# A change to a kernel

A Trainium2 kernel in raw Bass for eight cores. Each change is traced through the code before it is run; then its result is given, and at the end why.

## The inputs

From the reference program:

~~~python
D_MODEL = 1024
BATCH = 8
SEQ = 2048
DEPTH = 2
DEC_BATCH = 128
DEC_SEQ = 1
PAST_LEN = 16384
N_META = 16
POOL_WIDTH = D_MODEL // 2
POOL_WINDOWS = (2, 4, 8, 16)
POOL_GROUPS = len(POOL_WINDOWS)
POOL_GROUP_IN = POOL_WIDTH // POOL_GROUPS
POOL_GROUP_OUT = D_MODEL // POOL_GROUPS
POOL_HIST = max(POOL_WINDOWS) - 1
SSM_WIDTH = D_MODEL // 2
SSM_GROUP_CH = 16
SSM_GROUPS = SSM_WIDTH // SSM_GROUP_CH
SSM_STATE = 64
D_FF = 2816
CONV_W = 3
RMS_EPS = 1e-6
DT_MIN = 1e-3
DT_MAX = 1e-1
IN_COLS = POOL_WIDTH + SSM_WIDTH + 2 * D_MODEL
def setup_inputs(seed: int = 0) -> dict:
    key = jax.random.key(seed)
    ks = jax.random.split(key, 32)
    f32 = jnp.float32
    nrm = lambda k, shape, s: jax.random.normal(k, shape, f32) * s
    n_idx = jnp.arange(SSM_STATE, dtype=f32)
    return {
        "x_prompt": nrm(ks[0], (BATCH, SEQ, D_MODEL), 1.0),
        "x_sample": nrm(ks[1], (DEC_BATCH, DEC_SEQ, D_MODEL), 1.0),
        "state_pool": nrm(ks[2], (DEPTH, DEC_BATCH, POOL_HIST, POOL_WIDTH), 1.0),
        "state_ssm_re": nrm(ks[3], (DEPTH, DEC_BATCH, SSM_GROUPS, SSM_STATE), 0.5),
        "state_ssm_im": nrm(ks[4], (DEPTH, DEC_BATCH, SSM_GROUPS, SSM_STATE), 0.5),
        "state_conv": nrm(ks[5], (DEPTH, DEC_BATCH, CONV_W - 1, D_FF), 1.0),
        "meta_tokens": nrm(ks[6], (N_META, D_MODEL), 1.0),
        "norm1_g": 1.0 + nrm(ks[7], (DEPTH, D_MODEL), 0.01),
        "w_in": nrm(ks[8], (DEPTH, D_MODEL, IN_COLS), D_MODEL ** -0.5),
        "pool_w": nrm(ks[9], (DEPTH, POOL_GROUPS, POOL_GROUP_IN, POOL_GROUP_OUT), POOL_GROUP_IN ** -0.5),
        "pool_scale": 1.0 + nrm(ks[10], (DEPTH, D_MODEL), 0.1),
        "ssm_A_re": -0.5 + nrm(ks[11], (DEPTH, SSM_GROUPS, SSM_STATE), 0.01),
        "ssm_A_im": math.pi * n_idx + nrm(ks[12], (DEPTH, SSM_GROUPS, SSM_STATE), 0.01),
        "ssm_log_dt": jax.random.uniform(ks[13], (DEPTH, SSM_GROUPS), f32,
                                         math.log(DT_MIN), math.log(DT_MAX)),
        "ssm_B_re": nrm(ks[14], (DEPTH, SSM_GROUPS, SSM_STATE, SSM_GROUP_CH), SSM_GROUP_CH ** -0.5),
        "ssm_B_im": nrm(ks[15], (DEPTH, SSM_GROUPS, SSM_STATE, SSM_GROUP_CH), SSM_GROUP_CH ** -0.5),
        "ssm_C_re": nrm(ks[16], (DEPTH, SSM_GROUPS, SSM_GROUP_CH, SSM_STATE), SSM_STATE ** -0.5),
        "ssm_C_im": nrm(ks[17], (DEPTH, SSM_GROUPS, SSM_GROUP_CH, SSM_STATE), SSM_STATE ** -0.5),
        "ssm_D": nrm(ks[18], (DEPTH, SSM_WIDTH), 1.0),
        "w_glu": nrm(ks[19], (DEPTH, SSM_WIDTH, 2 * D_MODEL), SSM_WIDTH ** -0.5),
        "w_out": nrm(ks[20], (DEPTH, D_MODEL, D_MODEL), D_MODEL ** -0.5),
        "norm2_g": 1.0 + nrm(ks[21], (DEPTH, D_MODEL), 0.01),
        "w_up": nrm(ks[22], (DEPTH, D_MODEL, 2 * D_FF), D_MODEL ** -0.5),
        "conv_w": nrm(ks[23], (DEPTH, CONV_W, D_FF), CONV_W ** -0.5),
        "conv_b": nrm(ks[24], (DEPTH, D_FF), 0.02),
        "w_down": nrm(ks[25], (DEPTH, D_FF, D_MODEL), D_FF ** -0.5),
        "norm_f_g": 1.0 + nrm(ks[26], (D_MODEL,), 0.01),
    }
~~~

## The kernel

This version passes the check below. Parts that the changes do not touch are left out, as marked.

~~~python
import numpy as np
from contextlib import ExitStack
import concourse.bass as bass
import concourse.mybir as mybir
from concourse.bass_utils import run_bass_kernel_spmd
F32 = mybir.dt.float32
BF16 = mybir.dt.bfloat16
I32 = mybir.dt.int32
ALU = mybir.AluOpType
AF = mybir.ActivationFunctionType
AX = mybir.AxisListType
NCORES = 8
D = 1024
KT = 8
L = 2
DFF = 2816
FT = 22
# ... lines 18 to 20 left out
NSM = 16
NTOK = NPR + NSM
NBLK = 3
NU = NBLK * L
CH = 86
TBP = CH * 8
TWO_PI = float(2.0 * np.pi)
NK = 19
KLIST = [0, 1, 2, 3, 4, 5, 6, 7, 8, -8, -7, 7, 6, 5, 4, 3, 2, 1, 0]
V_N1, V_N2, V_NF, V_PSC, V_SSD, V_CW, V_CB, V_END = 0, 16, 32, 40, 56, 64, 196, 240
NTM = TBP + NSM
CB = CH + NSM
WT = 4 + 8 + 4 + FT
# ... lines 34 to 38 left out
        self.cur = self.base
        self.off = {}
# ... lines 41 to 45 left out
    def new(self, name, shape, dt=F32):
        self.off[name] = self.cur
        self.cur += self.size(shape, dt)
        assert self.cur <= self.top, ("SBUF overflow", name, self.cur, self.top)
        return self.nc.alloc_sbuf_tensor_at(name, shape, dt, offset=self.off[name])
    def at(self, name, shape, dt, off):
        end = off + self.size(shape, dt)
        assert end <= self.top, ("SBUF overflow", name, end, self.top)
        self.off[name] = off
        return self.nc.alloc_sbuf_tensor_at(name, shape, dt, offset=off), end
# ... lines 56 to 58 left out
def tokens(b):
    return TBP + (NSM if b == NBLK - 1 else 0)
def build_program():
    nc = bass.Bass("TRN2", target_bir_lowering=False)
    def dram_in(n, s):
        return nc.dram_tensor(n, list(s), F32, kind="ExternalInput").ap()
# ... lines 65 to 76 stand in the diff
    ssmC_d = dram_in("ssmC", [128, L, 2, 16, 16])
    stp_d = dram_in("stp", [128, L, 4, 16, 15])
    sth_d = dram_in("sth", [128, L, 2, 16, 16])
    stc_d = dram_in("stc", [128, L, FT, 16, 2])
    sp_raw = dram_in("sp_raw", [L, 16, 15, 512])
# ... lines 82 to 93 left out
    o_cp = dram_out("o_cp", [128, L, FT, 2])
    o_csn = dram_out("o_csn", [128, L, FT, 16])
    o_csh = dram_out("o_csh", [L, 16, 1, DFF])
    scr1 = nc.dram_tensor("scr1", [512, 8, 102], BF16, kind="Internal").ap()
# ... lines 98 to 104 stand in the diff
    maskt = A.new("maskt", [128, 128])
    invc = A.new("invc", [128, 4, 16])
# ... lines 107 to 113 left out
    sml = [A.new("sml%d" % l, [128, 7, 16]) for l in range(L)]
    Hend = A.new("Hend", [128, L, 2, 16])
# ... lines 116 to 122 stand in the diff
    upT = A.new("upT", [128, 4, 16 + NTM], BF16)
    dT = A.new("dT", [128, 4, NTM], BF16)
# ... lines 125 to 132 left out
    Hp = A.new("Hp", [128, 2, 2, 16, CB], BF16)
    gy = A.new("gy", [128, 4, NTM], BF16)
    sg = [A.new("sg%d" % i, [128, 3, NTM // 2]) for i in range(2)]
    usn = A.new("usn", [128, 4, 16])
    wG = [A.new("wG%d" % i, [128, 4, 256], BF16) for i in range(2)]
    wP = A.new("wP", [128, 4, 256], BF16)
# ... lines 139 to 148 left out
    Y8, o_ = A.at("Y8", [128, 32, CB], BF16, A.off["Gt"])
    ysT, o_ = A.at("ysT", [128, 4, 8, CB], BF16, o_)
    sq, _ = A.at("sq", [128, KT, NTM], BF16, A.off["Gt"])
    rt, _ = A.at("rt", [128, NTM], F32, A.off["T1"])
# ... lines 153 to 163 stand in the diff
    stcs, cur = A.at("stcs", [128, FT, 16, 2], F32, cur)
    yT, _ = A.at("yT", [128, KT, NTM], F32, zone)
    sA, sB, sC = [], [], []
    cur = zone
    for l in range(L):
        t, cur = A.at("sA%d" % l, [128, 3, 16], F32, cur)
        sA.append(t)
        t, cur = A.at("sB%d" % l, [128, 2, 16, 16], F32, cur)
        sB.append(t)
        t, cur = A.at("sC%d" % l, [128, 2, 16, 16], F32, cur)
        sC.append(t)
    kk, cur = A.at("kk", [128, 16, NK], F32, cur)
    cc, cur = A.at("cc", [128, 16, CH], F32, cur)
    t16 = []
    for i in range(12):
        t, cur = A.at("t16_%d" % i, [128, 16], F32, cur)
        t16.append(t)
    pk = []
    for i in range(6):
        t, cur = A.at("pk%d" % i, [128, 16, NK], F32, cur)
        pk.append(t)
    pki, cur = A.at("pki", [128, 16, NK], I32, cur)
    PWr, cur = A.at("PWr", [128, 16, NK], F32, cur)
    PWi, cur = A.at("PWi", [128, 16, NK], F32, cur)
    bbr, cur = A.at("bbr", [128, 16, 16], F32, cur)
    bbi, cur = A.at("bbi", [128, 16, 16], F32, cur)
    BTr, cur = A.at("BTr", [128, 16, 128], F32, cur)
    BTi, cur = A.at("BTi", [128, 16, 128], F32, cur)
    Ccr, cur = A.at("Ccr", [128, 16, 128], F32, cur)
    Cci, cur = A.at("Cci", [128, 16, 128], F32, cur)
    RCr, cur = A.at("RCr", [128, 16, 128], F32, cur)
    RCn = Ccr
    Z1, cur = A.at("Z1", [128, 16, 128], F32, cur)
    Z2, cur = A.at("Z2", [128, 16, 128], F32, cur)
# ... lines 198 to 205 left out
    def V(c0):
        return vecs[:, c0:c0 + 1]
    es = ExitStack()
    def sem(n):
        return es.enter_context(nc.semaphore(n))
    s_const = sem("const_landed")
    s_setl = [sem("ssm_in_landed%d" % l) for l in range(L)]
    s_kc = sem("kvec_cvec_landed")
    s_x = sem("x_landed")
# ... lines 215 to 221 stand in the diff
    s_wp = sem("wP_landed")
    s_wd = [sem("wD_landed%d" % i) for i in range(2)]
# ... lines 224 to 226 left out
    s_ysl = [sem("ysT_landed%d" % t) for t in range(4)]
    s_h0 = sem("h0s_landed")
# ... lines 229 to 234 stand in the diff
    s_sa = sem("setup_act")
    s_ptp = sem("pe_toep")
# ... lines 237 to 244 left out
    s_hT = sem("dve_hT")
# ... lines 246 to 263 left out
    s_sg = sem("act_sg")
    s_mz = sem("dve_merge_psum")
    s_mg = sem("dve_mg")
# ... lines 267 to 275 stand in the diff
    s_af = sem("dve_aff")
    s_pd = sem("pe_down")
# ... lines 278 to 287 left out
    def w_done(i):
# ... lines 289 to 291 left out
        if k < 12:
            return s_pm, 80 * u + 10 * (k - 3)
# ... lines 294 to 305 stand in the diff
        e.dma_start(out=vecs[:], in_=vecs_d).then_inc(s_const, 16)
        e.dma_start(out=ident[:], in_=ident_d).then_inc(s_const, 16)
# ... lines 308 to 315 left out
        for m in range(KT):
            e.dma_start(out=xT[:, m, 0:TBP], in_=x_tT[m * 128:(m + 1) * 128, 0:TBP]).then_inc(s_x, 16)
        n_out = 0
        for l in range(L):
            e.dma_start(out=o_psh[l], in_=sp_raw[l, :, 1:15, :]).then_inc(s_out, 16)
            e.dma_start(out=o_csh[l], in_=sc_raw[l, :, 1:2, :]).then_inc(s_out, 16)
# ... lines 322 to 325 left out
        for b in range(NBLK):
            last = b == NBLK - 1
            cb = CB if last else CH
            for l in range(L):
                u = L * b + l
                for t in range(4):
# ... lines 332 to 334 left out
                    e.dma_start(out=scr1[t * 128:(t + 1) * 128, :, 0:cb], in_=usT[:, t, :, 0:cb]).then_inc(s_scr1, 16)
                    n_s1 += 16
                    e.wait_ge(s_scr1, n_s1)
                    for s in range(8):
                        e.dma_start(out=U8[16 * s:16 * s + 16, 8 * t:8 * t + 8, 0:cb],
                                    in_=v1[:, 8 * t:8 * t + 8, s, 0:cb]).then_inc(s_u8[t], 16)
                if last:
# ... lines 342 to 344 left out
                    e.dma_start(out=o_hp[:, l], in_=Hend[:, l]).then_inc(s_out, 16)
# ... lines 346 to 349 left out
                    for g in range(4):
                        e.wait_ge(s_uh, 4 * l + g + 1)
                        e.dma_start(out=o_pp[:, l, g, :], in_=uhist[:, l, g, 1:16]).then_inc(s_out, 16)
# ... lines 353 to 357 left out
                for j in range(8):
                    e.dma_start(out=v2[:, :, j, 0:cb], in_=Y8[16 * j:16 * j + 16, :, 0:cb]).then_inc(s_scr2, 16)
                e.wait_ge(s_scr2, 128 * (u + 1))
                for t in range(4):
                    e.dma_start(out=ysT[:, t, :, 0:cb], in_=scr2[t * 128:(t + 1) * 128, :, 0:cb]).then_inc(s_ysl[t], 16)
# ... lines 363 to 374 stand in the diff
                    if m % 2:
                        e.wait_ge(s_ya, 4 * b + m // 2 + 1)
                    else:
                        e.wait_ge(s_yd, 4 * b + m // 2 + 1)
                    e.dma_start(out=xT[:, m, 0:nt2],
                                in_=x_tT[m * 128:(m + 1) * 128, (b + 1) * TBP:(b + 1) * TBP + nt2]).then_inc(s_x, 16)
            nt = tokens(b)
            for m in range(KT):
                e.wait_ge(s_yf, 8 * b + m + 1)
                e.dma_start(out=y_allT[m * 128:(m + 1) * 128, b * TBP:b * TBP + nt], in_=ysg[m % 2][:, 0:nt]).then_inc(s_y[m % 2], 16)
# ... lines 385 to 434 stand in the diff
                if k == 16:
                    e.wait_ge(s_fence, phase_ffn(u))
# ... lines 437 to 444 left out
    def pe_program(e):
        freed = [None] * 8
        at = [0]
        def bank(s, n):
            i = at[0] % 8
            at[0] += 1
            if freed[i] is not None:
                e.wait_ge(*freed[i])
            freed[i] = (s, n)
            return banks[i]
        for l in range(L):
            e.wait_ge(s_sa, 10 * l + 10)
            e.wait_ge(s_sd, 7 * l + 7)
            for q in range(8):
                pt = bank(s_tp, 8 * l + q + 1)
# ... lines 460 to 467 left out
            for ri in range(2):
                for q in range(4):
                    pt = bank(s_bin, 8 * l + 4 * ri + q + 1)
# ... lines 471 to 473 left out
        def stats(r, hv):
            for hi, (c0, n) in enumerate(hv):
                pt = bank(s_rt, 2 * r + hi + 1)
# ... lines 477 to 481 left out
        for b in range(NBLK):
            last = b == NBLK - 1
            cb = CB if last else CH
            hv = halves(tokens(b))
            for l in range(L):
                u = L * b + l
                q1, q2 = 2 * u, 2 * u + 1
                stats(norm_r(b, l, 0), hv)
# ... lines 490 to 496 stand in the diff
                            pt = bank(s_us if cg < 2 else s_up, 8 * u + z + 1)
# ... lines 498 to 504 stand in the diff
                    pt = bank(s_bx, 8 * u + q + 1)
                    pv = pt[:, 0:4 * cb].rearrange("p (a r c) -> p a r c", a=2, r=2)
# ... lines 507 to 514 left out
                for q in range(8):
                    pt = bank(s_y8, 8 * u + q + 1)
# ... lines 517 to 519 left out
                    for gg in range(4):
# ... lines 521 to 524 left out
                        e.matmul(o, lhsT=Cout[l][:, gp, 0, :], rhs=Hp[:, par, 0, gp, 0:cb], start=False, stop=False)
                        ins = e.matmul(o, lhsT=Cout[l][:, gp, 1, :], rhs=Hp[:, par, 1, gp, 0:cb], start=False, stop=True)
                    ins.then_inc(s_pt, 1)
                e.wait_ge(s_wp, 16 * (u + 1))
# ... lines 529 to 546 stand in the diff
                        e.matmul(p_yp[:, 0:n], lhsT=wP[:, m // 2, (m % 2) * 128:(m % 2) * 128 + 128], rhs=dT[:, m // 2, sl],
                                 start=True, stop=True).then_inc(s_pm, 1)
                        p_z1 = bank(s_mz, 2 * z + 2)
# ... lines 550 to 553 left out
                        p_z2 = bank(s_sg, 3 * z + 3)
                        for k in range(4):
                            ins = e.matmul(p_z2[:, 0:n], lhsT=gt[:, k, 128:256], rhs=gy[:, k, sl], start=k == 0, stop=k == 3)
                        ins.then_inc(s_pm, 1)
# ... lines 558 to 564 stand in the diff
                        for k in range(KT):
                            ins = e.matmul(pt[:, 0:n], lhsT=wt[:, k, (m % 2) * 128:(m % 2) * 128 + 128], rhs=mg[:, k, c0:c0 + n],
                                           start=k == 0, stop=k == KT - 1)
                        ins.then_inc(s_po, 1)
                stats(norm_r(b, l, 1), hv)
# ... lines 570 to 587 stand in the diff
                    e.wait_ge(s_wd[m % 2], 64 * u + 16 * (m // 2 + 1))
                    for hi, (c0, n) in enumerate(hv):
# ... lines 590 to 596 stand in the diff
    def act_program(e):
        for l in range(L):
# ... lines 599 to 604 left out
            e.activation(out=pk[3][:], in_=pk[2][:], func=AF.Sin, scale=TWO_PI).then_inc(s_sa, 1)
            e.wait_ge(s_sd, d0 + 3)
            e.activation(out=pk[4][:], in_=pk[5][:], func=AF.Sin, scale=TWO_PI).then_inc(s_sa, 1)
            e.wait_ge(s_sd, d0 + 4)
            e.activation(out=Ei[l][:], in_=Ei[l][:], func=AF.Sin, scale=TWO_PI).then_inc(s_sa, 1)
            e.wait_ge(s_sd, d0 + 5)
            e.activation(out=Er[l][:], in_=Er[l][:], func=AF.Sin, scale=TWO_PI).then_inc(s_sa, 1)
            e.wait_ge(s_sd, d0 + 6)
            e.copy(out=Cout[l][:, :, 0, :], in_=Ccr[:]).then_inc(s_sa, 1)
            e.wait_ge(s_sd, d0 + 7)
            e.copy(out=RCbr[0:64, :, 0, :], in_=RCr[0:64])
            e.copy(out=RCbr[64:128, :, 1, :], in_=RCr[64:128]).then_inc(s_sa, 1)
            e.copy(out=BTrb[:], in_=BTr[:]).then_inc(s_sa, 1)
            e.copy(out=BTib[:], in_=BTi[:]).then_inc(s_sa, 1)
# ... lines 619 to 624 left out
        at = [16 * L]
        def bank(n=1):
            i = at[0] % 8
            at[0] += n
            return banks[i]
# ... lines 630 to 640 left out
        for b in range(NBLK):
            last = b == NBLK - 1
            cb = CB if last else CH
            nt = tokens(b)
            hv = halves(nt)
            for l in range(L):
                u = L * b + l
                e.wait_ge(s_fence, phase_mix(u))
                if l == 0:
                    e.wait_ge(s_x, 128 * (b + 1))
                    e.wait_ge(s_init, 6)
                squares(norm_r(b, l, 0), hv, xT)
                roots(norm_r(b, l, 0), hv)
                for t in range(4):
                    for hi, (c0, n) in enumerate(hv):
                        pt = bank()
                        e.wait_ge(s_pu, 16 * u + 2 * t + hi + 1)
                        npr = n - NSM if (last and hi == 1) else n
# ... lines 659 to 665 left out
                e.copy(out=Rt[:], in_=sml[l][:, 0, :].unsqueeze(2).to_broadcast([128, 16, CH])).then_inc(s_ac, 1)
# ... lines 667 to 671 left out
                e.memzero(Hp[:]).then_inc(s_hz, 1)
                for q in range(8):
                    pt = bank()
# ... lines 675 to 677 left out
                    e.copy(out=Y8[:, 4 * q:4 * q + 4, 0:cb], in_=pt[:].rearrange("p (g c) -> p g c", g=4)[:, :, 0:cb]).then_inc(s_y8, 1)
# ... lines 679 to 687 left out
                for m in range(KT):
                    for hi, (c0, n) in enumerate(hv):
                        z = 16 * u + 2 * m + hi
                        if m >= 1:
# ... lines 692 to 727 stand in the diff
                e.copy(out=yT[:, m, 0:nt], in_=xT[:, m, 0:nt]).then_inc(s_ya, 1)
            r = 5 * b + 4
# ... lines 730 to 734 left out
    def dve_program(e):
        chain = [0]
        def tick():
            chain[0] += 1
            return chain[0]
        def tt(out, a, c, op):
            return e.tensor_tensor(out=out, in0=a, in1=c, op=op)
        e.memset(ones[:], 1.0).then_inc(s_init, 1)
# ... lines 743 to 751 stand in the diff
            sm = sml[l]
            dt_, lrd, lid = t16[0], t16[1], t16[2]
# ... lines 754 to 774 left out
            e.tensor_scalar(out=pk[4][:], in0=pk[1][:], scalar1=0.25, scalar2=None, op0=ALU.add).then_inc(s_dc, 1)
# ... lines 776 to 911 left out
        at = [16 * L]
        def bank(n=1):
            i = at[0] % 8
            at[0] += n
            return banks[i]
# ... lines 917 to 924 left out
        def norm(r, gcol, hv):
            squares(r, hv, xT)
            bank(2)
# ... lines 928 to 934 stand in the diff
            cb = CB if last else CH
            nt = tokens(b)
            hv = halves(nt)
            for l in range(L):
# ... lines 939 to 947 left out
                for g in range(4):
                    for hi, (c0, n) in enumerate(hv):
                        pt = bank()
                        e.wait_ge(s_pu, 16 * u + 8 + 2 * g + hi + 1)
                        e.tensor_copy(out=upT[:, g, 16 + c0:16 + c0 + n], in_=pt[:, 0:n]).then_inc(s_up, 1)
# ... lines 953 to 965 left out
                tt(hinit[:, 1, :], za, zb, ALU.add).then_inc(s_dc, 1)
# ... lines 967 to 1062 left out
                for g in range(4):
# ... lines 1064 to 1069 left out
                    for st in range(g + 1):
                        sh = 1 << st
                        dst = sc[st % 2]
                        tt(dst[:, lo + sh:16 + TBP], src[:, lo + sh:16 + TBP], src[:, lo:16 + TBP - sh], ALU.add).then_inc(s_dc, 1)
# ... lines 1074 to 1076 left out
                    e.tensor_copy(out=uhist[:, l, g, :], in_=ext[:, TBP:TBP + 16]).then_inc(s_uh if last else s_dc, 1)
# ... lines 1078 to 1088 left out
                    if last:
                        us = upT[:, g, 16 + TBP:16 + TBP + NSM]
                        e.wait_ge(s_hst, 16 * (l + 1))
                        e.tensor_reduce(out=hsum[:, g, :], in_=hsT[:, g, :, 15 - (w - 1):15], axis=AX.X, op=ALU.add).then_inc(s_dc, 1)
                        e.wait_ge(s_dc, tick())
                        tt(hsum[:, g, :], hsum[:, g, :], us, ALU.add).then_inc(s_dc, 1)
# ... lines 1095 to 1101 left out
                for t in range(4):
                    e.wait_ge(s_ysl[t], 16 * (u + 1))
                    e.scalar_tensor_tensor(out=ysT[:, t, :, 0:cb], in0=usT[:, t, :, 0:cb], scalar=V(V_SSD + l * 4 + t),
                                           in1=ysT[:, t, :, 0:cb], op0=ALU.mult, op1=ALU.add).then_inc(s_yst, 1)
                for m in range(KT):
                    for hi, (c0, n) in enumerate(hv):
                        z = 16 * u + 2 * m + hi
                        g0, g1, g2 = sg[hi][:, 0, 0:n], sg[hi][:, 1, 0:n], sg[hi][:, 2, 0:n]
                        bank(2)
                        p_yp, p_z1 = bank(), bank()
# ... lines 1112 to 1168 stand in the diff
                        z = 16 * u + 2 * m + hi + 1
# ... lines 1170 to 1177 stand in the diff
                e.tensor_copy(out=yT[:, m, 0:nt], in_=xT[:, m, 0:nt]).then_inc(s_yd, 1)
            r = 5 * b + 4
            e.wait_ge(s_ya, 4 * b + 4)
            squares(r, hv, yT)
# ... lines 1182 to 1202 left out
def _host_layouts(inp):
# ... lines 1204 to 1209 left out
    vecs = np.zeros((128, V_END), f32)
# ... lines 1211 to 1233 left out
    c["kvec"] = np.ascontiguousarray(np.broadcast_to(np.asarray(KLIST, f32)[None, None, :], (128, 16, NK)))
    c["cvec"] = np.ascontiguousarray(np.broadcast_to(np.arange(CH, dtype=f32)[None, None, :], (128, 16, CH)))
    invc = np.zeros((128, 4, 16), f32)
    for g in range(4):
# ... lines 1238 to 1249 stand in the diff
    st_pool = np.asarray(inp["state_pool"], f32)
    st_re = np.asarray(inp["state_ssm_re"], f32)
    st_im = np.asarray(inp["state_ssm_im"], f32)
    st_conv = np.asarray(inp["state_conv"], f32)
# ... lines 1254 to 1301 left out
    return tuple(np.ascontiguousarray(o, dtype=f32) for o in outs)
~~~

## The check

Each version is built for the chip and then run in the instruction-level simulator with its race detector on. The run must end, and the outputs must be finite and agree with the reference within bounds. A version can fail by a data race, a semaphore race, a deadlock, NaN or inf, wrong values, a read of memory that it has not written, or a refusal by the build. The simulator fills memory that was never written with NaN and refuses most reads of bytes that still belong to an earlier tile.

## Change 1, to the kernel above

~~~diff
--- before.py
+++ after.py
@@ -65,12 +65,10 @@
     def dram_out(n, s):
         return nc.dram_tensor(n, list(s), F32, kind="ExternalOutput").ap()
     x_tT = dram_in("x_tT", [D, NTOK])
-    w_in = dram_in("w_in", [L, D, 3072])
-    pool_w = dram_in("pool_w", [L, 4, 128, 256])
-    w_glu = dram_in("w_glu", [L, 512, 2048])
-    w_out = dram_in("w_out", [L, D, D])
-    w_up = dram_in("w_up", [L, D, 2 * DFF])
-    w_down = dram_in("w_down", [L, DFF, D])
+    w_tiles = dram_in("w_tiles", [L, WT, 128, KT, 256])
+    pool_w = dram_in("pool_w", [L, 128, 4, 256])
+    glu_tiles = dram_in("glu_tiles", [L, KT, 128, 4, 256])
+    down_tiles = dram_in("down_tiles", [L, KT, 128, FT, 128])
     vecs_d = dram_in("vecs", [128, V_END])
     ssmA_d = dram_in("ssmA", [128, L, 3, 16])
     ssmB_d = dram_in("ssmB", [128, L, 2, 16, 16])
@@ -98,7 +96,8 @@
     scr2 = nc.dram_tensor("scr2", [512, 8, 102], BF16, kind="Internal").ap()
     A = Alloc(nc)
     xT = A.new("xT", [128, KT, NTM])
-    hT = A.new("hT", [128, KT, NTM], BF16)
+    hT = A.new("hT", [128, KT, 2 + NTM], BF16)
+    htail = A.new("htail", [128, L, KT, 2], BF16)
     rstd = A.new("rstd", [128, NTM])
     vecs = A.new("vecs", [128, V_END])
     ident = A.new("ident", [128, 128])
@@ -116,7 +115,7 @@
     hinit = A.new("hinit", [128, 2, 16])
     tini = A.new("tini", [128, 2, 16])
     uhist = A.new("uhist", [128, L, 4, 16])
-    ghist = A.new("ghist", [128, L, FT, 2])
+    psc2 = A.new("psc2", [128, 16])
     fpad = A.new("fpad", [128, 1])
     wW = [A.new("wW%d" % i, [128, KT, 256], BF16) for i in range(3)]
     zone = A.cur
@@ -153,11 +152,15 @@
     mg, o_ = A.at("mg", [128, KT, NTM], BF16, A.off["usT"])
     assert o_ <= A.off["Gt"]
     a_ff, cur = A.at("a_ff", [128, FT, NTM], BF16, zone)
-    gS, cbf, gcb, vS, wD = [], [], [], [], []
-    for part, name, cols in ((gS, "gS", 2 + NTM), (cbf, "cb", NTM), (gcb, "gc", NTM), (vS, "vS", NTM)):
-        for i in range(2):
-            t, cur = A.at(name + str(i), [128, cols], F32, cur)
-            part.append(t)
+    cbf, gcb, wD = [], [], []
+    for i in range(4):
+        t, cur = A.at("cb%d" % i, [128, NTM // 2], F32, cur)
+        cbf.append(t)
+    for i in range(4):
+        t, cur = A.at("gc%d" % i, [128, NTM // 2], F32, cur)
+        gcb.append(t)
+    gsn, cur = A.at("gsn", [128, FT, 2 + NSM], F32, cur)
+    cur = max(cur, A.off["Hp"])
     for i in range(2):
         t, cur = A.at("wD%d" % i, [128, FT, 128], BF16, cur)
         wD.append(t)
@@ -215,7 +218,7 @@
     s_out = sem("out_stored")
     s_ohs = sem("hs_new_stored")
     s_psn = sem("usn_stored")
-    s_csn = [sem("g_sample_stored%d" % i) for i in range(2)]
+    s_csn = sem("gsn_stored")
     s_y = [sem("y_stored%d" % i) for i in range(2)]
     s_w = [sem("wW_landed%d" % i) for i in range(3)]
     s_wg = [sem("wG_landed%d" % i) for i in range(2)]
@@ -229,6 +232,7 @@
     s_hst = sem("hsT_landed")
     s_stc = sem("stcs_landed")
     s_init = sem("dve_init")
+    s_psc = sem("dve_psc2")
     s_dc = sem("dve_chain")
     s_ac = sem("act_chain")
     s_sd = sem("setup_dve")
@@ -267,9 +271,8 @@
     s_po = sem("pe_out")
     s_xo = sem("dve_x_out")
     s_pg = sem("pe_up")
-    s_gh = sem("dve_ghist_in")
-    s_g = sem("act_g_out")
-    s_v = sem("act_v_out")
+    s_hh = sem("dve_h_halo")
+    s_g = sem("act_gsn")
     s_cb = sem("act_cb")
     s_cc = sem("dve_conv")
     s_gc = sem("act_gelu")
@@ -294,12 +297,6 @@
         if k < 16:
             return s_po, 16 * u + 4 * (k - 11)
         return s_pg, 4 * FT * u + 4 * (k - 15)
-    w_landed = []
-    total = [0, 0, 0]
-    for i in range(NU * WT):
-        k = i % WT
-        total[i % 3] += 32 if (4 <= k < 12 or k >= 16) else 16
-        w_landed.append(total[i % 3])
     def norm_r(b, l, second):
         return 5 * b + 2 * l + second
     def sp_program(e):
@@ -363,12 +360,9 @@
                 if last:
                     e.wait_ge(s_fence, phase_mix(u) + 1)
                     e.dma_start(out=stcs[:], in_=stc_d[:, l]).then_inc(s_stc, 16)
-                    for j in range(FT):
-                        e.wait_ge(s_cc, FT * u + j + 1)
-                        e.wait_ge(s_g, 2 * (FT * u + j + 1))
-                        e.dma_start(out=o_csn[:, l, j, :], in_=gS[j % 2][:, 2 + TBP:2 + TBP + NSM]).then_inc(s_csn[j % 2], 16)
-                        e.dma_start(out=o_cp[:, l, j, :], in_=ghist[:, l, j, :]).then_inc(s_out, 16)
-                        n_out += 16
+                    e.wait_ge(s_g, FT * (l + 1))
+                    e.dma_start(out=o_csn[:, l], in_=gsn[:, :, 2:2 + NSM]).then_inc(s_csn, 16)
+                    e.dma_start(out=o_cp[:, l], in_=gsn[:, :, 0:2]).then_inc(s_csn, 16)
             if not last:
                 nt2 = tokens(b + 1)
                 for m in range(KT):
@@ -385,50 +379,29 @@
         e.wait_ge(s_out, n_out)
         e.wait_ge(s_ohs, 16 * L)
         e.wait_ge(s_psn, 64 * L)
-        for i in range(2):
-            e.wait_ge(s_csn[i], 16 * L * FT // 2)
+        e.wait_ge(s_csn, 32 * L)
         e.wait_ge(s_y[0], 64 * NBLK)
         e.wait_ge(s_y[1], 64 * NBLK)
     def pool_program(e):
         def load_w(i):
             u, k = divmod(i, WT)
-            l = u % L
             if i >= 3:
                 e.wait_ge(*w_done(i - 3))
-            t, s = wW[i % 3], s_w[i % 3]
-            vin = w_in[l].rearrange("(kt p) c -> p kt c", p=128)
-            if k < 4:
-                c0 = (2, 3, 0, 1)[k] * 256
-                e.dma_start(out=t[:], in_=vin[:, :, c0:c0 + 256]).then_inc(s, 16)
-            elif k < 12:
-                m = k - 4
-                e.dma_start(out=t[:, :, 0:128], in_=vin[:, :, 1024 + m * 128:1152 + m * 128]).then_inc(s, 16)
-                e.dma_start(out=t[:, :, 128:256], in_=vin[:, :, 2048 + m * 128:2176 + m * 128]).then_inc(s, 16)
-            elif k < 16:
-                m = 2 * (k - 12)
-                e.dma_start(out=t[:], in_=w_out[l].rearrange("(kt p) c -> p kt c", p=128)[:, :, m * 128:m * 128 + 256]).then_inc(s, 16)
-            else:
-                j = k - 16
-                vup = w_up[l].rearrange("(kt p) c -> p kt c", p=128)
-                e.dma_start(out=t[:, :, 0:128], in_=vup[:, :, j * 128:(j + 1) * 128]).then_inc(s, 16)
-                e.dma_start(out=t[:, :, 128:256], in_=vup[:, :, DFF + j * 128:DFF + (j + 1) * 128]).then_inc(s, 16)
+            e.dma_start(out=wW[i % 3][:], in_=w_tiles[u % L, k]).then_inc(s_w[i % 3], 16)
         def load_g(u, m):
             if m >= 2:
                 e.wait_ge(s_pm, 80 * u + 10 * (m - 1))
-            v = w_glu[u % L].rearrange("(kt p) c -> p kt c", p=128)
-            e.dma_start(out=wG[m % 2][:, :, 0:128], in_=v[:, :, m * 128:(m + 1) * 128]).then_inc(s_wg[m % 2], 16)
-            e.dma_start(out=wG[m % 2][:, :, 128:256], in_=v[:, :, 1024 + m * 128:1152 + m * 128]).then_inc(s_wg[m % 2], 16)
+            e.dma_start(out=wG[m % 2][:], in_=glu_tiles[u % L, m]).then_inc(s_wg[m % 2], 16)
         def load_d(u, m):
             if m >= 2:
                 e.wait_ge(s_pd, 16 * u + 2 * (m - 1))
-            v = w_down[u % L].rearrange("(kt p) c -> p kt c", p=128)
-            e.dma_start(out=wD[m % 2][:], in_=v[:, :, m * 128:(m + 1) * 128]).then_inc(s_wd[m % 2], 16)
+            e.dma_start(out=wD[m % 2][:], in_=down_tiles[u % L, m]).then_inc(s_wd[m % 2], 16)
         for i in range(3):
             load_w(i)
         for u in range(NU):
             i0 = u * WT
             e.wait_ge(s_fence, phase_mix(u))
-            e.dma_start(out=wP[:], in_=pool_w[u % L].rearrange("g p c -> p g c")).then_inc(s_wp, 16)
+            e.dma_start(out=wP[:], in_=pool_w[u % L]).then_inc(s_wp, 16)
             load_g(u, 0)
             load_g(u, 1)
             for k in range(WT):
@@ -490,7 +463,7 @@
                 for cg in range(4):
                     i = u * WT + cg
                     wt = wW[i % 3]
-                    e.wait_ge(s_w[i % 3], w_landed[i])
+                    e.wait_ge(s_w[i % 3], 16 * (i // 3 + 1))
                     for ci in range(2):
                         for hi, (c0, n) in enumerate(hv):
                             z = 4 * (cg % 2) + 2 * ci + hi
@@ -498,7 +471,7 @@
                             for k in range(KT):
                                 if cg == 0 and ci == 0:
                                     e.wait_ge(s_hT, 16 * q1 + 8 * hi + k + 1)
-                                ins = e.matmul(pt[:, 0:n], lhsT=wt[:, k, ci * 128:(ci + 1) * 128], rhs=hT[:, k, c0:c0 + n],
+                                ins = e.matmul(pt[:, 0:n], lhsT=wt[:, k, ci * 128:(ci + 1) * 128], rhs=hT[:, k, 2 + c0:2 + c0 + n],
                                                start=k == 0, stop=k == KT - 1)
                             ins.then_inc(s_pu, 1)
                 for q in range(8):
@@ -529,18 +502,19 @@
                 for m in range(KT):
                     i = u * WT + 4 + m
                     wt, gt = wW[i % 3], wG[m % 2]
-                    e.wait_ge(s_w[i % 3], w_landed[i])
-                    e.wait_ge(s_wg[m % 2], 128 * u + 32 * (m // 2 + 1))
+                    e.wait_ge(s_w[i % 3], 16 * (i // 3 + 1))
+                    e.wait_ge(s_wg[m % 2], 64 * u + 16 * (m // 2 + 1))
                     for hi, (c0, n) in enumerate(hv):
                         z = 16 * u + 2 * m + hi
                         sl = slice(c0, c0 + n)
+                        hsl = slice(2 + c0, 2 + c0 + n)
                         p_gp = bank(s_sg, 3 * z + 1)
                         for k in range(KT):
-                            ins = e.matmul(p_gp[:, 0:n], lhsT=wt[:, k, 0:128], rhs=hT[:, k, sl], start=k == 0, stop=k == KT - 1)
+                            ins = e.matmul(p_gp[:, 0:n], lhsT=wt[:, k, 0:128], rhs=hT[:, k, hsl], start=k == 0, stop=k == KT - 1)
                         ins.then_inc(s_pm, 1)
                         p_gs = bank(s_sg, 3 * z + 2)
                         for k in range(KT):
-                            ins = e.matmul(p_gs[:, 0:n], lhsT=wt[:, k, 128:256], rhs=hT[:, k, sl], start=k == 0, stop=k == KT - 1)
+                            ins = e.matmul(p_gs[:, 0:n], lhsT=wt[:, k, 128:256], rhs=hT[:, k, hsl], start=k == 0, stop=k == KT - 1)
                         ins.then_inc(s_pm, 1)
                         p_yp = bank(s_mz, 2 * z + 1)
                         e.wait_ge(s_dT, 4 * u + m // 2 + 1)
@@ -558,7 +532,7 @@
                 for m in range(KT):
                     i = u * WT + 12 + m // 2
                     wt = wW[i % 3]
-                    e.wait_ge(s_w[i % 3], w_landed[i])
+                    e.wait_ge(s_w[i % 3], 16 * (i // 3 + 1))
                     for hi, (c0, n) in enumerate(hv):
                         pt = bank(s_xo, 16 * u + 2 * m + hi + 1)
                         e.wait_ge(s_mg, 16 * u + 15 + hi)
@@ -570,18 +544,20 @@
                 for j in range(FT):
                     i = u * WT + 16 + j
                     wt = wW[i % 3]
-                    e.wait_ge(s_w[i % 3], w_landed[i])
+                    e.wait_ge(s_w[i % 3], 16 * (i // 3 + 1))
                     for hi, (c0, n) in enumerate(hv):
                         z = 2 * (FT * u + j) + hi
-                        p_g = bank(s_g, z + 1)
+                        p_g = bank(s_cc, z + 1)
                         for k in range(KT):
                             if j == 0:
                                 e.wait_ge(s_hT, 16 * q2 + 8 * hi + k + 1)
-                            ins = e.matmul(p_g[:, 0:n], lhsT=wt[:, k, 0:128], rhs=hT[:, k, c0:c0 + n], start=k == 0, stop=k == KT - 1)
+                            if j == 0 and k == 0 and hi == 0:
+                                e.wait_ge(s_hh, 2 * u + 1)
+                            ins = e.matmul(p_g[:, 0:2 + n], lhsT=wt[:, k, 0:128], rhs=hT[:, k, c0:c0 + 2 + n], start=k == 0, stop=k == KT - 1)
                         ins.then_inc(s_pg, 1)
-                        p_v = bank(s_v, z + 1)
+                        p_v = bank(s_af, z + 1)
                         for k in range(KT):
-                            ins = e.matmul(p_v[:, 0:n], lhsT=wt[:, k, 128:256], rhs=hT[:, k, c0:c0 + n], start=k == 0, stop=k == KT - 1)
+                            ins = e.matmul(p_v[:, 0:n], lhsT=wt[:, k, 128:256], rhs=hT[:, k, 2 + c0:2 + c0 + n], start=k == 0, stop=k == KT - 1)
                         ins.then_inc(s_pg, 1)
                 for m in range(KT):
                     wt = wD[m % 2]
@@ -590,7 +566,7 @@
                         pt = bank(s_xd, 16 * u + 2 * m + hi + 1)
                         for k in range(FT):
                             if m == 0 and hi == 0 and k in (0, FT - 2):
-                                e.wait_ge(s_af, FT * u + (FT - 2 if k == 0 else FT))
+                                e.wait_ge(s_af, 2 * FT * u + 2 * (FT - 2 if k == 0 else FT))
                             ins = e.matmul(pt[:, 0:n], lhsT=wt[:, k, :], rhs=a_ff[:, k, c0:c0 + n], start=k == 0, stop=k == FT - 1)
                         ins.then_inc(s_pd, 1)
             stats(5 * b + 4, hv)
@@ -692,36 +668,37 @@
                             e.wait_ge(s_mg, z - 1)
                         p_gp, p_gs, _, _, p_z2 = bank(), bank(), bank(), bank(), bank()
                         e.wait_ge(s_pm, 5 * z + 1)
-                        e.activation(out=sg[hi][:, 0, 0:n], in_=p_gp[:, 0:n], func=AF.Sigmoid).then_inc(s_sg, 1)
+                        e.activation(out=sg[hi][:, 0, 0:n], in_=p_gp[:, 0:n], func=AF.Tanh, scale=0.5).then_inc(s_sg, 1)
                         e.wait_ge(s_pm, 5 * z + 2)
-                        e.activation(out=sg[hi][:, 1, 0:n], in_=p_gs[:, 0:n], func=AF.Sigmoid).then_inc(s_sg, 1)
+                        e.activation(out=sg[hi][:, 1, 0:n], in_=p_gs[:, 0:n], func=AF.Tanh, scale=0.5).then_inc(s_sg, 1)
                         e.wait_ge(s_pm, 5 * z + 5)
-                        e.activation(out=sg[hi][:, 2, 0:n], in_=p_z2[:, 0:n], func=AF.Sigmoid).then_inc(s_sg, 1)
+                        e.activation(out=sg[hi][:, 2, 0:n], in_=p_z2[:, 0:n], func=AF.Tanh, scale=0.5).then_inc(s_sg, 1)
                 bank(16)
                 e.wait_ge(s_fence, phase_ffn(u))
                 squares(norm_r(b, l, 1), hv, xT)
                 roots(norm_r(b, l, 1), hv)
+                def gelu(f, n):
+                    e.wait_ge(s_cc, f + 1)
+                    if f >= 4:
+                        e.wait_ge(s_af, f - 3)
+                    e.activation(out=gcb[f % 4][:, 0:n], in_=cbf[f % 4][:, 0:n], func=AF.Gelu_apprx_tanh).then_inc(s_gc, 1)
                 for j in range(FT):
-                    f = FT * u + j
-                    gs_, vs_, cb_, gc_ = gS[j % 2], vS[j % 2], cbf[j % 2], gcb[j % 2]
-                    if j >= 2:
-                        e.wait_ge(s_cc, f - 1)
-                        e.wait_ge(s_af, f - 1)
-                        if last:
-                            e.wait_ge(s_csn[j % 2], 16 * (l * FT // 2 + j // 2))
                     for hi, (c0, n) in enumerate(hv):
-                        z = 2 * f + hi
-                        p_g, p_v = bank(), bank()
-                        e.wait_ge(s_pg, 2 * z + 1)
-                        e.copy(out=gs_[:, 2 + c0:2 + c0 + n], in_=p_g[:, 0:n]).then_inc(s_g, 1)
-                        e.wait_ge(s_pg, 2 * z + 2)
-                        e.copy(out=vs_[:, c0:c0 + n], in_=p_v[:, 0:n]).then_inc(s_v, 1)
-                    e.wait_ge(s_gh, f + 1)
-                    e.wait_ge(s_g, 2 * f + 2)
-                    e.activation(out=cb_[:, 0:TBP], in_=gs_[:, 0:TBP], func=AF.Identity,
-                                 scale=V(V_CW + l * 3 * FT + j), bias=V(V_CB + l * FT + j)).then_inc(s_cb, 1)
-                    e.wait_ge(s_cc, f + 1)
-                    e.activation(out=gc_[:, 0:nt], in_=cb_[:, 0:nt], func=AF.Gelu_apprx_tanh).then_inc(s_gc, 1)
+                        f = 2 * (FT * u + j) + hi
+                        npr = n - NSM if (last and hi == 1) else n
+                        p_g = bank(2)
+                        e.wait_ge(s_pg, 2 * f + 1)
+                        if f >= 4:
+                            e.wait_ge(s_gc, f - 3)
+                        e.activation(out=cbf[f % 4][:, 0:npr], in_=p_g[:, 0:npr], func=AF.Identity,
+                                     scale=V(V_CW + l * 3 * FT + j), bias=V(V_CB + l * FT + j)).then_inc(s_cb, 1)
+                        if npr < n:
+                            if j == 0 and l > 0:
+                                e.wait_ge(s_csn, 32 * l)
+                            e.copy(out=gsn[:, j, :], in_=p_g[:, npr:n + 2]).then_inc(s_g, 1)
+                        if f > 2 * FT * u:
+                            gelu(f - 1, hv[(f - 1) % 2][1])
+                gelu(2 * FT * (u + 1) - 1, hv[1][1])
                 bank(16)
             e.wait_ge(s_fence, phase_fin(b))
             for m in range(1, KT, 2):
@@ -743,9 +720,11 @@
         e.memset(epsb[:], 1e-6).then_inc(s_init, 1)
         e.memset(Hend[:], 0.0).then_inc(s_init, 1)
         e.memset(uhist[:], 0.0).then_inc(s_init, 1)
-        e.memset(ghist[:], 0.0).then_inc(s_init, 1)
+        e.memset(htail[:], 0.0).then_inc(s_init, 1)
         e.memset(hinit[:], 0.0).then_inc(s_init, 1)
         e.wait_ge(s_const, 64)
+        e.tensor_scalar(out=psc2[:], in0=vecs[:, V_PSC:V_PSC + 16], scalar1=2.0, scalar2=None, op0=ALU.mult).then_inc(s_psc, 1)
+        e.wait_ge(s_psc, 1)
         e.wait_ge(s_kc, 32)
         for l in range(L):
             d0, a0 = 7 * l, 10 * l
@@ -928,7 +907,7 @@
             for hi, (c0, n) in enumerate(hv):
                 e.wait_ge(s_dc, recips(r, hi, c0, n))
                 for m in range(KT):
-                    e.scalar_tensor_tensor(out=hT[:, m, c0:c0 + n], in0=xT[:, m, c0:c0 + n], scalar=V(gcol + m),
+                    e.scalar_tensor_tensor(out=hT[:, m, 2 + c0:2 + c0 + n], in0=xT[:, m, c0:c0 + n], scalar=V(gcol + m),
                                            in1=rstd[:, c0:c0 + n], op0=ALU.mult, op1=ALU.mult).then_inc(s_hT, 1)
         for b in range(NBLK):
             last = b == NBLK - 1
@@ -1112,57 +1091,68 @@
                         bank()
                         e.wait_ge(s_sg, 3 * z + 1)
                         e.wait_ge(s_pm, 5 * z + 3)
-                        e.scalar_tensor_tensor(out=g0, in0=p_yp[:, 0:n], scalar=V(V_PSC + l * 8 + m), in1=g0,
-                                               op0=ALU.mult, op1=ALU.mult).then_inc(s_mz, 1)
+                        e.scalar_tensor_tensor(out=g0, in0=g0, scalar=1.0, in1=p_yp[:, 0:n], op0=ALU.add, op1=ALU.mult).then_inc(s_mz, 1)
                         e.wait_ge(s_sg, 3 * z + 3)
                         e.wait_ge(s_pm, 5 * z + 4)
-                        tt(g2, p_z1[:, 0:n], g2, ALU.mult).then_inc(s_mz, 1)
+                        e.scalar_tensor_tensor(out=g2, in0=g2, scalar=1.0, in1=p_z1[:, 0:n], op0=ALU.add, op1=ALU.mult).then_inc(s_mz, 1)
                         e.wait_ge(s_mz, 2 * z + 2)
-                        tt(g2, g2, g1, ALU.mult).then_inc(s_dc, 1)
+                        e.scalar_tensor_tensor(out=g2, in0=g1, scalar=1.0, in1=g2, op0=ALU.add, op1=ALU.mult).then_inc(s_dc, 1)
                         e.wait_ge(s_dc, tick())
-                        tt(mg[:, m, c0:c0 + n], g0, g2, ALU.add).then_inc(s_mg, 1)
+                        e.scalar_tensor_tensor(out=mg[:, m, c0:c0 + n], in0=g0, scalar=psc2[:, l * 8 + m:l * 8 + m + 1], in1=g2,
+                                               op0=ALU.mult, op1=ALU.add).then_inc(s_mg, 1)
                 for m in range(KT):
                     for hi, (c0, n) in enumerate(hv):
                         pt = bank()
                         z = 16 * u + 2 * m + hi + 1
                         e.wait_ge(s_po, z)
-                        tt(xT[:, m, c0:c0 + n], xT[:, m, c0:c0 + n], pt[:, 0:n], ALU.add).then_inc(s_xo, 1)
+                        e.scalar_tensor_tensor(out=xT[:, m, c0:c0 + n], in0=pt[:, 0:n], scalar=0.25, in1=xT[:, m, c0:c0 + n],
+                                               op0=ALU.mult, op1=ALU.add).then_inc(s_xo, 1)
                 if last:
                     e.wait_ge(s_ohs, 16 * (l + 1))
                     e.wait_ge(s_psn, 64 * (l + 1))
                 e.wait_ge(s_xo, 16 * (u + 1))
                 e.memset(fpad[:], 0.0).then_inc(s_fence, 1)
                 norm(norm_r(b, l, 1), V_N2 + l * 8, hv)
-                bank(4 * FT)
+                e.tensor_copy(out=hT[:, :, 0:2], in_=htail[:, l]).then_inc(s_hh, 1)
+                e.wait_ge(s_hh, 2 * u + 1)
+                e.wait_ge(s_hT, 32 * u + 32)
+                e.tensor_copy(out=htail[:, l], in_=hT[:, :, TBP:TBP + 2]).then_inc(s_hh, 1)
                 if last:
                     e.wait_ge(s_stc, 16 * (l + 1))
+                def product(f, p_v):
+                    j = f // 2 - FT * u
+                    c0, n = hv[f % 2]
+                    e.wait_ge(s_gc, f + 1)
+                    e.wait_ge(s_pg, 2 * f + 2)
+                    tt(a_ff[:, j, c0:c0 + n], gcb[f % 4][:, 0:n], p_v[:, 0:n], ALU.mult).then_inc(s_af, 1)
+                before = None
                 for j in range(FT):
-                    f = FT * u + j
-                    gs_, vs_, cb_, gc_ = gS[j % 2], vS[j % 2], cbf[j % 2], gcb[j % 2]
-                    cw = [V(V_CW + (l * 3 + k) * FT + j) for k in range(3)]
-                    bias = V(V_CB + l * FT + j)
-                    if u >= L or j >= 2:
-                        e.wait_ge(s_cc, f if j < 2 else f - 1)
-                    e.tensor_copy(out=gs_[:, 0:2], in_=ghist[:, l, j, :]).then_inc(s_gh, 1)
-                    e.wait_ge(s_gh, f + 1)
-                    e.wait_ge(s_g, 2 * f + 2)
-                    e.wait_ge(s_cb, f + 1)
-                    e.scalar_tensor_tensor(out=cb_[:, 0:TBP], in0=gs_[:, 1:1 + TBP], scalar=cw[1], in1=cb_[:, 0:TBP],
-                                           op0=ALU.mult, op1=ALU.add).then_inc(s_dc, 1)
-                    e.wait_ge(s_dc, tick())
-                    e.scalar_tensor_tensor(out=cb_[:, 0:TBP], in0=gs_[:, 2:2 + TBP], scalar=cw[2], in1=cb_[:, 0:TBP],
-                                           op0=ALU.mult, op1=ALU.add)
-                    if last:
-                        cs = cb_[:, TBP:TBP + NSM]
-                        e.tensor_scalar(out=cs, in0=stcs[:, j, :, 0], scalar1=cw[0], scalar2=bias, op0=ALU.mult, op1=ALU.add).then_inc(s_dc, 1)
+                    for hi, (c0, n) in enumerate(hv):
+                        f = 2 * (FT * u + j) + hi
+                        npr = n - NSM if (last and hi == 1) else n
+                        p_g, p_v = bank(), bank()
+                        cb_ = cbf[f % 4]
+                        cw = [V(V_CW + (l * 3 + k) * FT + j) for k in range(3)]
+                        if npr < n:
+                            cs = cb_[:, npr:n]
+                            e.tensor_scalar(out=cs, in0=stcs[:, j, :, 0], scalar1=cw[0], scalar2=V(V_CB + l * FT + j),
+                                            op0=ALU.mult, op1=ALU.add).then_inc(s_dc, 1)
+                            e.wait_ge(s_dc, tick())
+                            e.scalar_tensor_tensor(out=cs, in0=stcs[:, j, :, 1], scalar=cw[1], in1=cs, op0=ALU.mult, op1=ALU.add).then_inc(s_dc, 1)
+                            tick()
+                        e.wait_ge(s_cb, f + 1)
+                        e.scalar_tensor_tensor(out=cb_[:, 0:npr], in0=p_g[:, 1:1 + npr], scalar=cw[1], in1=cb_[:, 0:npr],
+                                               op0=ALU.mult, op1=ALU.add).then_inc(s_dc, 1)
                         e.wait_ge(s_dc, tick())
-                        e.scalar_tensor_tensor(out=cs, in0=stcs[:, j, :, 1], scalar=cw[1], in1=cs, op0=ALU.mult, op1=ALU.add).then_inc(s_dc, 1)
-                        e.wait_ge(s_dc, tick())
-                        e.scalar_tensor_tensor(out=cs, in0=gs_[:, 2 + TBP:2 + TBP + NSM], scalar=cw[2], in1=cs, op0=ALU.mult, op1=ALU.add)
-                    e.tensor_copy(out=ghist[:, l, j, :], in_=gs_[:, TBP:TBP + 2]).then_inc(s_cc, 1)
-                    e.wait_ge(s_gc, f + 1)
-                    e.wait_ge(s_v, 2 * f + 2)
-                    tt(a_ff[:, j, 0:nt], gc_[:, 0:nt], vs_[:, 0:nt], ALU.mult).then_inc(s_af, 1)
+                        if npr < n:
+                            e.wait_ge(s_g, FT * l + j + 1)
+                            e.scalar_tensor_tensor(out=cs, in0=p_g[:, 2 + npr:2 + n], scalar=cw[2], in1=cs, op0=ALU.mult, op1=ALU.add)
+                        e.scalar_tensor_tensor(out=cb_[:, 0:npr], in0=p_g[:, 2:2 + npr], scalar=cw[2], in1=cb_[:, 0:npr],
+                                               op0=ALU.mult, op1=ALU.add).then_inc(s_cc, 1)
+                        if before is not None:
+                            product(*before)
+                        before = (f, p_v)
+                product(*before)
                 for m in range(KT):
                     for hi, (c0, n) in enumerate(hv):
                         pt = bank()
@@ -1170,8 +1160,7 @@
                         e.wait_ge(s_pd, z)
                         tt(xT[:, m, c0:c0 + n], xT[:, m, c0:c0 + n], pt[:, 0:n], ALU.add).then_inc(s_xd, 1)
                 if last:
-                    e.wait_ge(s_csn[0], 8 * (l + 1) * FT)
-                    e.wait_ge(s_csn[1], 8 * (l + 1) * FT)
+                    e.wait_ge(s_csn, 32 * (l + 1))
                 e.wait_ge(s_xd, 16 * (u + 1))
                 e.memset(fpad[:], 0.0).then_inc(s_fence, 1)
             for m in range(0, KT, 2):
@@ -1238,12 +1227,33 @@
         invc[:, g, :] = 1.0 / np.minimum(2 << g, np.arange(16) + 1)
     c["invc"] = invc
     return c
+def _weight_tiles(inp):
+    f32 = np.float32
+    wi, wg, wo, wu, wd = (np.asarray(inp[k], f32) for k in ("w_in", "w_glu", "w_out", "w_up", "w_down"))
+    def cols(w, l, *starts):
+        n = 256 // len(starts)
+        t = np.concatenate([w[l][:, c:c + n] for c in starts], axis=1)
+        return t.reshape(-1, 128, 256).transpose(1, 0, 2)
+    wt = np.empty((L, WT, 128, KT, 256), f32)
+    gt = np.empty((L, KT, 128, 4, 256), f32)
+    for l in range(L):
+        for k in range(4):
+            wt[l, k] = cols(wi, l, (2, 3, 0, 1)[k] * 256)
+        for m in range(KT):
+            wt[l, 4 + m] = cols(wi, l, 1024 + m * 128, 2048 + m * 128)
+            gt[l, m] = cols(wg, l, m * 128, 1024 + m * 128)
+        for m in range(4):
+            wt[l, 12 + m] = cols(wo, l, m * 256)
+        for j in range(FT):
+            wt[l, 16 + j] = cols(wu, l, j * 128, DFF + j * 128)
+    pw = np.ascontiguousarray(np.asarray(inp["pool_w"], f32).transpose(0, 2, 1, 3))
+    dt = np.ascontiguousarray(wd.reshape(L, FT, 128, KT, 128).transpose(0, 3, 2, 1, 4))
+    return {"w_tiles": wt, "glu_tiles": gt, "pool_w": pw, "down_tiles": dt}
 _PROG = None
 def make_in_maps(inp, cores=range(NCORES)):
     f32 = np.float32
     common = _host_layouts(inp)
-    for k in ("w_in", "pool_w", "w_glu", "w_out", "w_up", "w_down"):
-        common[k] = np.ascontiguousarray(np.asarray(inp[k], f32))
+    common.update(_weight_tiles(inp))
     xp = np.asarray(inp["x_prompt"], f32)
     xs = np.asarray(inp["x_sample"], f32)
     meta = np.asarray(inp["meta_tokens"], f32)
~~~

### Trace

**Step 1. Hunks in order.**
- DRAM inputs: `w_tiles`, `glu_tiles` and `down_tiles` are new, and `pool_w` is re-laid.
- `hT` gains two leading columns. `htail` and `psc2` are new; `ghist` goes.
- FFN zone: four `cbf`, four `gcb` (352 columns each), `gsn`. `gS` and `vS` go, and `wD` starts no lower than `Hp`.
- Semaphores: `s_csn` becomes single, `s_psc` and `s_hh` are new, `s_gh` and `s_v` go, and `s_g` now counts `gsn` copies.
- SP: one pair of DMAs from `gsn` per last-block layer. Pool: one DMA per weight tile.
- PE: `hT` indices shift by 2, the g matmul gets `2 + n` columns, and the releases become `s_cc` and `s_af`.
- ACT: tanh gates; FFN per half, read straight from PSUM. DVE: matching gate algebra, halo copies, per-half convolution and delayed product.
- Host: `_weight_tiles`.

**Step 2. Weight counts and layouts.** Does `16 * (i // 3 + 1)` match? Tile i is load number i//3+1 on `s_w[i % 3]`, at 16 each: i=0 gives 16, i=100 gives 544, i=227 gives 1216. Load i waits for `w_done(i - 3)`, so one load per semaphore is in flight. `s_wg` gets four loads of 16 per unit and parity, matching `64 * u + 16 * (m // 2 + 1)`. On the host, `reshape(L, FT, 128, KT, 128).transpose(0, 3, 2, 1, 4)` gives (l, m, p, kt, c), which is `down_tiles`. `cols` gives (p, kt, 256), with four kt for `w_glu`. The casting DMAs are on gpsimd, where the Trainium skill's DMA page puts casts. These agree.

**Step 3. Gate algebra.** With t = tanh(x/2), 1+t is twice the sigmoid. `g0` holds 2σ·yp, `g2` holds 2σ·z1 and then 4σσ·z1. Multiplying `g0` by `psc2` (twice the scale) makes `mg` four times the old value, and 0.25 at `xT` restores it. `psc2` is written after `s_const` reaches 64 and followed by `e.wait_ge(s_psc, 1)`. Each new instruction has one PSUM tensor operand. Values hold.

**Step 4. Halo.** Token t sits at column t+2. The tail copy takes `TBP:TBP + 2`, columns 688 and 689, which are tokens 686 and 687. Its wait `32 * u + 32` equals two norms of 16 per unit. `s_hh` gets two increments per unit: at u=0 PE waits for 1, at u=5 for 11, reached only by that unit's head copy. The head copy needs no PE matmul of that FFN, so there is no cycle. For hi=1, c0=344, the read starts at column 344 (token 342), written by the earlier half. The zeroed `htail` precedes ACT's `s_init` wait of 6, and DVE's norm follows ACT's roots. This closes.

**Step 5. Space.** Before `wD`, the zone now needs 30976 + 5632 + 5632 + 1584 = 43824 bytes, against 53520 before. From `Hp`, `wD` and `stcs` need 14080, while the mixer buffers from `Hp` to `wP` already need 33536. Persistent growth is 32 + 64 + 64 against 352 removed. A g matmul is at most 354 columns, inside a bank of 512.

**Step 6. FFN loop counts.** Is the rotation deadlock-free? Each f uses two banks; 44 f per unit give 88 on PE, ACT (`bank(2)`) and DVE, a multiple of eight. At f=0, ACT writes cbf[0], DVE convolves and raises `s_cc` to 1. At f=1, ACT issues Identity 1, then gelu(0) with `s_cc` ≥ 1; DVE finishes f=1 and runs product(0) with `s_gc` ≥ 1. At f=20, Identity waits `s_gc` ≥ 17, so gelu(16) is done, itself after `s_cc` 17. gelu(20) waits `s_af` ≥ 17. At f=43 the closing gelu and product serve the tail. PE reuses banks four f later, after `s_cc` and `s_af` of that f. The down projection waits for `2 * FT * u + 2 * FT`, the total of products.

**Step 7. Sample columns.** DVE writes `cs` before waiting `s_cb`: might gelu(f-4) still read that buffer? product(f-2), in the previous trip, waited for `s_gc` ≥ f-1, later than gelu(f-4). The second `s_dc` increment is not waited alone, but the next wait covers it. `gsn` takes `p_g[:, npr:n + 2]`, with npr=336 and n=352: 18 columns, two prompt tails then 16 samples.

**Step 8. gsn storage.** `s_g` reaches 22 then 44, matching `FT * (l + 1)`. The two DMAs share `s_csn`, but every wait asks for the full 32 per layer. Layer 1's copy waits for 32, and DVE waits before its fence.

**Step 9. Two engines on one bank.** p_g now has two readers. Usually Identity finishes first, through `s_cb`. In block 2 with hi=1, ACT issues Identity with `.then_inc(s_cb, 1)` and directly afterwards `e.copy(out=gsn[:, j, :], in_=p_g[:, npr:n + 2])`. What holds DVE's first read back? At u=4, j=0, hi=1, f=177: DVE passes `e.wait_ge(s_cb, f + 1)` at 178 and issues the multiply-add on `p_g[:, 1:1 + npr]`. The wait `e.wait_ge(s_g, FT * l + j + 1)` stands only after that instruction and its `s_dc` wait. ACT's copy needs only, at j=0 of layer 1, an `s_csn` count. So ACT reads columns 336 to 353 while DVE reads 1 to 336 of the same bank, on all 128 partitions, with no order either way.

The Trainium skill's PSUM page says that ScalarE and VectorE reading one bank × quadrant together collide, reads against reads and disjoint columns included. The late `s_g` wait protects the bank's release and the sample read, not this one. The pair recurs for 22 values of j in two layers.

**Step 10. Remaining banks.** p_v has DVE as its only reader. In the gates, ACT reads p_gp, p_gs and p_z2, and DVE reads p_yp and p_z1, all different banks. Release to PE is ordered, since `s_cc` follows DVE's `s_g` wait.

**Step 11. Weighing.** Counts, layouts, values, space and slots agree. The one unclosed place is the ACT copy of `gsn` beside DVE's first convolution read of the same p_g bank, first met in block 2, layer 0, j=0. No SBUF byte is at risk there and no write is involved, so the failure depends on the checker treating two reads of a bank as a conflict, as the page does. The forecast is a PSUM bank conflict, with real doubt left.

Verdict before the run: it fails with a data race (chance of passing: 45 in 100).

### Result

The version failed with a data race.

~~~text
PsumBankConflict: PSUM bank conflict (core 0): DVE READ(pb2) and the earlier Activation READ(pb2) both use PSUM bank 2, partitions 0-31, and nothing orders them: the earlier instruction is Activation instruction #932 and engine DVE is only synchronized with Activation instructions through #931.
Prior Instruction I-2835 : ACT TensorCopy out=[dt.float32@gsn_113_set:[[396, 128], [1, 18]]] in=[dt.float32@pb2_set+336:[[512, 128], [1, 18]]]  update:S[act_gsn]++1
Current Instruction I-7714 : DVE TensorScalarPtr out=[dt.float32@cb1_106_set:[[352, 128], [1, 336]]] in=[dt.float32@pb2_set+1:[[512, 128], [1, 336]], dt.float32@vecs_47_set+86:[[240, 128], [1, 1]], dt.float32@cb1_106_set:[[352, 128], [1, 336]]] op0=AluOpType.mult reverse0=False op1=AluOpType.add reverse1=False apply_transpose=False is_tensor_scalar_addr=False is_scalar_tensor_tensor=True is_tensor_tensor_scan=False negate_second_output=False  update:S[dve_chain]++1
~~~

## Trying a fix

Step 9 found it: ACT #932, I-2835, is the 18-column `gsn` copy from pb2+336; DVE I-7714 is the multiply-add from pb2+1. `s_cb` covers only #931, the Identity. The existing `s_g` wait must precede that first DVE read.

~~~diff
--- before.py
+++ after.py
@@ -1142,9 +1142,10 @@
                             tick()
                         e.wait_ge(s_cb, f + 1)
+                        if npr < n:
+                            e.wait_ge(s_g, FT * l + j + 1)
                         e.scalar_tensor_tensor(out=cb_[:, 0:npr], in0=p_g[:, 1:1 + npr], scalar=cw[1], in1=cb_[:, 0:npr],
                                                op0=ALU.mult, op1=ALU.add).then_inc(s_dc, 1)
                         e.wait_ge(s_dc, tick())
                         if npr < n:
-                            e.wait_ge(s_g, FT * l + j + 1)
                             e.scalar_tensor_tensor(out=cs, in0=p_g[:, 2 + npr:2 + n], scalar=cw[2], in1=cs, op0=ALU.mult, op1=ALU.add)
                         e.scalar_tensor_tensor(out=cb_[:, 0:npr], in0=p_g[:, 2:2 + npr], scalar=cw[2], in1=cb_[:, 0:npr],
~~~

The moved wait orders all three DVE reads of `p_g` after ACT's copy, for each of the 22 values of j in both layers. No count or byte changes. ACT's copy never needs the DVE result of its own f, and its layer 1 `s_csn` wait is already met before layer 0's closing fence, so no cycle appears. The remaining risk is a fault later in the run, in space reuse or in values, that this stop hid. Chance of passing: 87 in 100.

The patched version passed the check.

The clean run confirms that the moved wait orders the pair in both layers, and the check found no further fault behind it; the patched version was not run on a chip. The patch cures the fault with a wait the change already had, giving up only the overlap of DVE's first multiply-add with ACT's `gsn` copy. The forecast's three DVE reads and 22 values of j are right, and no other printed place needs mending.

## Why change 1 failed

The rule that decides the case is in the Trainium skill's PSUM page: two different engines on one bank × quadrant at once collide, reads against reads included, whichever columns they take. On a chip an overlap would do harm: the page reports error 1004 and mostly wrong data for colliding readers.

Before the change ACT copied `p_g` to `gs_`, and DVE convolved from that SBUF tile, so the bank had one reader.

The trace in hindsight. The forecast before the first run was right. Step 9 decided it: it followed `s_cb` past the Identity and found the copy behind it unordered. Its numbers hold: with FT = 22, u=4, j=0, hi=1 the formula gives 2·88 + 1 = 177, and the wait is for 178.

Three sentences in other steps are too wide, and none of them changes a conclusion. Step 3 says that each new instruction has one PSUM tensor operand; the one that multiplies `g2` by `g1` and the one that writes `mg` have none, so "at most one" is right. Step 4's c0=344 holds in blocks 0 and 1; in block 2 the second half has 336 prompt columns and starts at 352. Step 7 puts `product(f-2)` in the previous trip; at j=0 it is the closing `product(*before)` of the unit before, which also waited for `s_gc` ≥ f-1.

The result settles the doubt in step 11 whether the checker treats two reads as a conflict. Step 5's byte counts follow from printed shapes; the allocator's size rule and limit are left out, but the patched version, which keeps every allocation, was built and passed, which bears the space out.

To carry over. When an engine that used to copy a PSUM bank out is changed so that two engines read the bank directly, check that each access of one engine to a bank and quadrant is ordered before or after each access of the other, reads included. A wait for the one access whose result is used does not cover a later access by the same engine.
